# A change to a kernel

A Trainium2 kernel in raw Bass. Each change is traced through the code before it is run; then its result is given, and at the end why.

## The inputs

From the reference program:

~~~python
D_MODEL = 1024
BATCH = 1
SEQ = 256
DEPTH = 4
MEM_LEN = 256
N_MIXERS = 3
MIX_W = 3 * D_MODEL // 4
XATTN_HEADS = 4
XATTN_W = D_MODEL - MIX_W
XATTN_HD = XATTN_W // XATTN_HEADS
DA_HD = 64
DA_HEADS = MIX_W // (2 * DA_HD)
Q_BLOCK = 128
N_BUCKETS = 32
MAX_DISTANCE = 128
HG_DK = 128
HG_HEADS = MIX_W // HG_DK
HG_DV = MIX_W // HG_HEADS
HG_CHUNK = 64
CONV_W = 3
D_FF = ((8 * D_MODEL // 3 + 255) // 256) * 256
LN_EPS = 1e-5
ALPHA = (2 * DEPTH) ** 0.25
BETA = (8 * DEPTH) ** -0.25
N_ATTN = (DEPTH + 2) // 3
N_HGRN = (DEPTH + 1) // 3
N_CONV = DEPTH // 3
ATTN_IN = 3 * MIX_W + XATTN_W
HGRN_IN = 5 * MIX_W + XATTN_W
CONV_IN = 3 * MIX_W + XATTN_W
kernel_name = 'hybrid_diffattn_hgrn2_shortconv_encoder'
_drawn_inputs = setup_inputs
def setup_inputs(seed: int = 0) -> dict:
    key = jax.random.key(seed)
    ks = jax.random.split(key, 18)
    def nrm(k, shape, scale):
        return jax.random.normal(k, shape, jnp.float32) * scale
    return {
        'x': nrm(ks[0], (BATCH, SEQ, D_MODEL), 1.0),
        'mem': nrm(ks[1], (BATCH, MEM_LEN, D_MODEL), 1.0),
        'rel_bias': nrm(ks[2], (N_BUCKETS, DA_HEADS), 0.5),
        'attn_w_in': nrm(ks[3], (N_ATTN, D_MODEL, ATTN_IN), D_MODEL ** -0.5),
        'attn_lambda': nrm(ks[4], (N_ATTN, 4, DA_HD), 0.1),
        'attn_subln': 1.0 + nrm(ks[5], (N_ATTN, 2 * DA_HD), 0.02),
        'hgrn_w_in': nrm(ks[6], (N_HGRN, D_MODEL, HGRN_IN), D_MODEL ** -0.5),
        'hgrn_lower_bound': 1.0 + nrm(ks[7], (DEPTH, 2, MIX_W), 0.1),
        'hgrn_norm': 1.0 + nrm(ks[8], (N_HGRN, MIX_W), 0.02),
        'conv_w_in': nrm(ks[9], (N_CONV, D_MODEL, CONV_IN), D_MODEL ** -0.5),
        'conv_w': nrm(ks[10], (N_CONV, CONV_W, MIX_W), CONV_W ** -0.5),
        'mem_w_kv': nrm(ks[11], (DEPTH, D_MODEL, 2 * XATTN_W), D_MODEL ** -0.5),
        'w_o': nrm(ks[12], (DEPTH, D_MODEL, D_MODEL), BETA * D_MODEL ** -0.5),
        'ln_gain': 1.0 + nrm(ks[13], (DEPTH, 2, D_MODEL), 0.02),
        'ln_bias': nrm(ks[14], (DEPTH, 2, D_MODEL), 0.02),
        'ffn_w_up': nrm(ks[15], (DEPTH, D_MODEL, 2 * D_FF), D_MODEL ** -0.5),
        'ffn_conv': nrm(ks[16], (DEPTH, CONV_W, 2 * D_FF), CONV_W ** -0.5),
        'ffn_w_down': nrm(ks[17], (DEPTH, D_FF, D_MODEL), BETA * D_FF ** -0.5),
    }
def setup_inputs(seed=0):
    import zlib
    import numpy as np
    out = dict(_drawn_inputs(seed))
    spreads = {}
    factors = {'attn_subln': 8.0, 'hgrn_lower_bound': 8.0, 'hgrn_norm': 25.421}
    for name, (base, spread) in spreads.items():
        noise = np.random.default_rng([zlib.crc32(name.encode()), seed]).standard_normal(out[name].shape)
        drawn = base * np.exp(spread * noise) if base else spread * noise
        out[name] = __import__('jax').numpy.asarray(drawn.astype(out[name].dtype))
    for name, factor in factors.items():
        out[name] = (out[name] * factor).astype(out[name].dtype)
    return out
~~~

## The kernel

This version passes the check below. Parts that the changes do not touch are left out, as marked.

~~~python
import math
from contextlib import ExitStack
import numpy as np
import concourse.bass as bass
from concourse import mybir
P = 128
SEQ = 256
D = 1024
KT = D // P
TT = SEQ // P
DEPTH = 4
MIX = 768
HEADS = MIX // P
PAIRS = HEADS // 2
XH = 4
XHD = 64
XW = XH * XHD
HD = 64
NB = 32
MAXD = 128
DFF = 2816
GROUPS = DFF // (2 * P)
UPT = 2 * DFF // P
EPS = 1e-5
ALPHA = (2 * DEPTH) ** 0.25
UNIT = 8 * P
WARM_UP = 2
WARM_X = (2, 3)
WARM_NORM = 6
RAW, SPLIT, AHEAD = 5, 5, 4
LEVELS = 8
ALU = mybir.AluOpType
ACT = mybir.ActivationFunctionType
F32 = mybir.dt.float32
F32R = mybir.dt.float32r
U8 = mybir.dt.uint8
AX = mybir.AxisListType.X
def layer_kind(layer):
    return ("attn", "hgrn", "conv")[layer % 3]
def make_schedule():
    chunks, items = [], []
    def split_units(u):
        items.extend([("hi", u), ("lo", u)])
    late = []
    LATER = {"UA": "taps", "UB": "taps", "FF": "gates", "FB": "gates", "HQ": "queries"}
    def chunk(form, role, layer, index, between=(), after=(), held=False):
        c = len(chunks)
        chunks.append((form, role, layer, index))
        split_units(2 * c + AHEAD)
        items.append(("half", c, 0))
        items.extend(between)
        items.extend(late)
        late.clear()
        if role in LATER:
            late.append((LATER[role], c))
        if not held:
            split_units(2 * c + 1 + AHEAD)
        items.append(("half", c, 1))
        items.extend(after)
    items.append(("turn", "x", 0))
    split_units(0)
    items.append(("turn", "x", 1))
    for u in range(1, AHEAD):
        split_units(u)
    norms = 0
    for layer in range(DEPTH):
        kind = layer_kind(layer)
        it = lambda name, *a: (name, layer, *a)
        chunk("F", "XQ", layer, 0)
        if layer == 0:
            items.extend([("bias_rows",), ("turn", "mem", 0)])
        if kind == "attn":
            order = [("F", "QK", h) for h in range(HEADS)] + [("T", "V", p) for p in range(PAIRS)]
            at = {0: [it("xlog", 0)], 1: [it("xexp", 0)], 2: [it("xprob", 0), it("xlog", 1)],
                  3: [it("xexp", 1), it("log", 0)], 4: [it("exp", 0), it("xprob", 1)],
# ... lines 76 to 96 left out
        else:
            order = []
            for p in range(PAIRS):
                order += [("F", "FF", p), ("F", "FB", p), ("F", "HQ", p)]
            order += [("T", "HV", p) for p in range(PAIRS)]
            order += [("F", "HG", p) for p in range(PAIRS)]
            at = {0: [it("xlog", 0), it("xexp", 0), it("xlog", 1), it("xexp", 1)], 1: [it("xprob", 0), it("xprob", 1)],
                  4: [it("xturn", 0)], 5: [it("xpv", 0)], 6: [it("xturn", 1)], 7: [it("xpv", 1)]}
            at[26], at[28] = [("seed", 2 * layer, 0)], [("seed", 2 * layer, 1)]
            for p, first in enumerate((7, 14, 21)):
                for n in range(LEVELS + 1):
                    at.setdefault(first + n, []).append(it("level", p, n))
                    if n + 1 < LEVELS:
                        at[first + n].append(it("keys", p, n + 1))
            for h, more in {20: [it("hpv", 0)], 22: [it("ms", 0)], 23: [it("tok", 0)], 24: [it("hpv", 1)],
                            25: [it("ms", 1)], 26: [it("scale", 0), it("tok", 1)], 29: [it("scale", 1)], 30: [it("hpv", 2)],
                            31: [it("ms", 2)], 32: [it("tok", 2)], 33: [it("scale", 2)]}.items():
                at.setdefault(h, []).extend(more)
        order += [("O", "WO", (n, pair)) for n, pair in enumerate((3, 0, 1))]
        for n, (form, role, index) in enumerate(order):
            chunk(form, role, layer, index, between=at.get(2 * n, []), after=at.get(2 * n + 1, []),
                  held=role == "WO" and index[0] == 2)
        def close(form, role, index, following):
            nonlocal norms
            c, m = len(chunks), norms
            chunks.append((form, role, layer, index))
            last = m == 2 * DEPTH - 1
            items.extend([("half", c, 0), ("stats", m, 0), ("hi", 2 * c - 1 + AHEAD), ("half", c, 1)])
            items.extend([("norm", m, 0), ("lo", 2 * c - 1 + AHEAD), ("hi", 2 * c + AHEAD)])
            items.append(("stats", m, 1))
            items.extend([("norm", m, 1), ("turn", m, 0)] if following else [("norm", m, 1)] if last else
# ... lines 128 to 158 left out
    return chunks, [i for i in items if i[0] not in ("hi", "lo") or i[1] < units]
def trunk_kernel(nc, stream, x, mem, rel_bias, ln, lam, subln, lower, hnorm, cconv, fconv,
                 ident_c, onehot_c, masks_c, out):
    chunks, items = make_schedule()
    nchunks = len(chunks)
    n_last_o = {layer: None for layer in range(DEPTH)}
    proj_ord = {}
# ... lines 166 to 170 left out
    for c, (form, role, layer, index) in enumerate(chunks):
        role_ord[c] = seen.get(role, 0)
        seen[role] = role_ord[c] + 1
    sig_ord = {c: n for n, c in enumerate(c for c, ch in enumerate(chunks) if ch[1] in ("FF", "FB", "HQ", "HG"))}
    value_ord = {}
    for c, (form, role, layer, index) in enumerate(chunks):
        if role in ("V", "HV"):
# ... lines 178 to 180 left out
    for pos, item in enumerate(items):
# ... lines 182 to 192 left out
    EARLY_TURN = (2 * DEPTH - 2, 1)
# ... lines 194 to 198 left out
    for pos, item in enumerate(items):
# ... lines 200 to 206 left out
        elif name in ("turn", "xturn"):
# ... lines 208 to 210 left out
        elif name in ("turnw", "bias_rows"):
# ... lines 212 to 214 left out
        elif name in ("scale", "hpv") and layer_kind(item[1]) == "hgrn":
            banks = (1 - level_bank,)
        elif name in ("xpv", "scale", "hpv") or (name == "pv" and item[2] % 2 == 0):
# ... lines 218 to 229 left out
    with ExitStack() as ctx:
        def sb(name, shape, dt=F32):
            return ctx.enter_context(nc.sbuf_tensor(name, shape, dt))
        def sem(name):
            return ctx.enter_context(nc.semaphore(name))
        PAIR = [ctx.enter_context(nc.psum_tensor(f"pair{b}", [P, 2, 512], F32)) for b in range(2)]
        PROJ, SIDE = [t[:, 0, :] for t in PAIR], [t[:, 1, :] for t in PAIR]
        ACC = [ctx.enter_context(nc.psum_tensor(f"acc{b}", [P, 512], F32)) for b in range(4)]
# ... lines 238 to 254 left out
        with ExitStack() as place:
            def here(name, shape, dt=F32):
                return place.enter_context(nc.sbuf_tensor(name, shape, dt))
            prob = here("prob", [P, 2, 2, 2, SEQ])
            xprobT = here("xprobT", [P, 2, 2, SEQ])
        with ExitStack() as place:
            gate = here("gate", [P, PAIRS, 512])
            OD = here("od", [P, PAIRS, 2, 2, P])
# ... lines 263 to 286 left out
        qd = sb("qd", [P, 2, HEADS, SEQ])
        ke = sb("ke", [P, 2, HEADS, SEQ])
        tot = sb("tot", [P, 2, HEADS * SEQ])
        QD, KE, TOT = [[t[:, d] for d in range(2)] for t in (qd, ke, tot)]
        q0 = sb("q0", [P, HEADS, SEQ])
        ksum = sb("ksum", [P, HEADS, SEQ])
        DG = sb("dg", [P, PAIRS, 2, 2, P])
        with ExitStack() as place:
            zeros = here("zeros", [P, 512])
        sig = sb("sig", [P, 2, 512])
# ... lines 297 to 323 left out
        def level_keys(p):
            return ex[:].rearrange("p a b c s -> p (a b c s)")[:, p * 512:(p + 1) * 512]
        def crossed(of, lower, start, count, b):
            other = HEADS * SEQ
            return bass.AP(tensor=of, offset=lower * other + start,
                           ap=[[2 * other, P], [2 * b, count // (2 * b)], [b + (1 - 2 * lower) * other, 2], [1, b]])
        def block_parts(of, p, b, upper, count):
            other = HEADS * SEQ
            return bass.AP(tensor=of, offset=2 * p * SEQ + upper * b,
                           ap=[[2 * other, P], [other + (1 - 2 * upper) * b, 2], [2 * b, SEQ // b],
                               [1 if count else 0, b]])
        def head_out(layer, p):
            return QD[0][:, 2 * p:2 * p + 2, :].rearrange("p h s -> p (h s)") if layer == 1 else a_out[:, p, :]
        def head_sq(layer, p):
            return QD[1][:, 2 * p:2 * p + 2, :].rearrange("p h s -> p (h s)") if layer == 1 else a_sq[:, p, :]
# ... lines 339 to 356 left out
        scale_done, scale_hi, scale_read, mix_ready, xmix_ready = sem("scale_done"), sem("scale_hi"), sem("scale_read"), sem("mix_ready"), sem("xmix_ready")
        lower_out, hid_ready, cv_ready, conv_ready, silu_ready, g_ready = sem("lower_out"), sem("hid_ready"), sem("cv_ready"), sem("conv_ready"), sem("silu_ready"), sem("g_ready")
        var_ready, rstd_ready, x_ready = sem("var_ready"), sem("rstd_ready"), sem("x_ready")
        sig_ready, sig_used, off_ready = sem("sig_ready"), sem("sig_used"), sem("off_ready")
        level_done = [sem(f"level_done{p}") for p in range(PAIRS)]
        level_read = [sem(f"level_read{p}") for p in range(PAIRS)]
        fw_ready = [sem(f"fw_ready{p}") for p in range(PAIRS)]
# ... lines 364 to 367 left out
        scratch = nc.dram_tensor("bias_scratch", [HEADS, 512], F32, kind="Internal").ap()
# ... lines 369 to 373 left out
        SMALL = 16 * (len(small) - 2 + 1)
        def first_of(layer, roles):
            return next(c for c, ch in enumerate(chunks) if ch[2] == layer and ch[1] in roles)
        load_gains = {}
        for layer in range(DEPTH):
            load_gains[first_of(layer, ("XQ",)) + 8] = 2 * layer
            load_gains[first_of(layer, ("UA",)) + 8] = 2 * layer + 1
        def act_of(form, role, layer, index):
            if role in ("KM", "VM"):
                return [lambda k, s: memT_hi[:, k, s], lambda k, s: memT_lo[:, k, s]]
            if role == "WO":
                return [lambda k, s: mixT_hi[:, 2 * index[1] + k, s], lambda k, s: mixT_lo[:, 2 * index[1] + k, s]]
            if role == "DN":
                g = index[1] % 2
                return [lambda k, s: gT_hi[:, g, k, s], lambda k, s: gT_lo[:, g, k, s]]
            return [lambda k, s: xT_hi[:, k, s], lambda k, s: xT_lo[:, k, s]]
        def norms_before(layer, role):
            return 2 * layer + (1 if role in ("UA", "UB") else 0)
        def proj_read(n):
            c = proj_chunk[n]
            form, role, layer, index = chunks[c]
            u = role_ord[c]
            return {"XQ": lambda: (xq_ready, u + 1), "KM": lambda: (km_ready, u + 1), "VM": lambda: (vm_ready, u + 1),
                    "QK": lambda: (qk_ready, u + 1), "V": lambda: (v_ready, value_ord[layer, index] + 1),
                    "HV": lambda: (v_ready, value_ord[layer, index] + 1),
                    "UA": lambda: (hid_ready, 2 * u + 1), "UB": lambda: (hid_ready, 2 * u + 2),
                    "FF": lambda: (sig_ready, sig_ord[c] + 1), "FB": lambda: (sig_ready, sig_ord[c] + 1),
                    "HQ": lambda: (sig_used, sig_ord[c] + 1), "HG": lambda: (sig_used, sig_ord[c] + 1),
                    "CG": lambda: (prod_ready, u + 1), "CB": lambda: (gb_read, u + 1)}[role]()
        def logits_read(n):
            return (exp_ready if logit_name[n] == "xlog" else max_ready), n + 1
# ... lines 405 to 421 left out
        def scale_hi_count(layer, p):
            return sum(1 for i in items if i[0] == "scale" and layer_kind(i[1]) == "attn" and i[1:] <= (layer, p))
        def x_count(m, t, h):
            return 2 * (TT * m + t) + h + 1
        def side_bank(pos, k=0):
            return SIDE[side_ord[pos, k][0]]
        def turn_bank(pos, b):
            return ACC[b] if items[pos][1:] == EARLY_TURN else side_bank(pos, b)
# ... lines 430 to 436 left out
            def load_unit(u):
                sp.dma_start(raw[:, u % RAW, :], stream[u // 2, :, (u % 2) * UNIT:(u % 2 + 1) * UNIT]).then_inc(
                    raw_landed[u % RAW], 16)
# ... lines 440 to 445 left out
            def load_small(n):
                if n < len(small):
                    dst, src = small[n]
                    sp.dma_start(dst[:], src).then_inc(small_landed, 16)
                elif n == len(small):
                    sp.dma_start(lam_w[:], bass.AP(tensor=lam.tensor, offset=0, ap=[[0, P], [1, 2 * 4 * HD]])).then_inc(
                        small_landed, 16)
            def load_bias():
                sp.dma_start(bias[:], bass.AP(tensor=scratch.tensor, offset=1,
                                              ap=[[1, P], [512, HEADS], [1, 384]])).then_inc(bias_landed, 16)
# ... lines 456 to 482 left out
        def _(pe):
            def side(pos, k=0):
                b, n = side_ord[pos, k]
                if n:
                    pe.wait_ge(*side_read(b, n - 1))
                return SIDE[b]
            def logits_banks(pos):
                n = logit_ord[pos]
                if n >= 2:
                    pe.wait_ge(*logits_read(n - 2))
                return ACC[2 * (n % 2)], ACC[2 * (n % 2) + 1]
            def half(c, i, pos, begun=False):
# ... lines 495 to 501 left out
                if i == 0:
                    if role in ("KM", "VM"):
                        pe.wait_ge(turn_lo, 8)
                    elif role == "WO":
# ... lines 506 to 508 left out
                        else:
                            pe.wait_ge(mix_ready, PAIRS * layer + index[1] + 1)
                    elif role == "DN":
                        pe.wait_ge(g_ready, GROUPS * layer + index[1] + 1)
# ... lines 513 to 574 left out
                else:
                    def add(c, ks, t, h):
                        b_hi, b_lo = act_of(*chunks[c])
                        n, tok, dst, at = chunks[c][3][0], slice(t * P, (t + 1) * P), ACC[2 * t + h][:], slice(h * 512, h * 512 + 512)
                        for k in ks:
                            slot = (2 * c + k) % SPLIT
                            end = n == chunks_of_sum - 1 and k == 1
                            pe.matmul(dst, b_hi(k, tok), w_hi[:, slot, at], start=False, stop=False, skip_group_check=True)
                            pe.matmul(dst, b_hi(k, tok), w_lo[:, slot, at], start=False, stop=False, skip_group_check=True)
                            last = pe.matmul(dst, b_lo(k, tok), w_hi[:, slot, at], start=False, stop=end, skip_group_check=True)
                        return last
                    if final and i == 0:
                        add(c, (0, 1), 0, 0).then_inc(acc_done, 1)
                        add(c, (0, 1), 0, 1).then_inc(acc_done, 1)
                        return
                    if final:
                        for k in range(2):
                            add(c - 1, (k,), 1, 0)
                            add(c - 1, (k,), 1, 1).then_inc(unit_done, 1)
                        add(c, (0, 1), 1, 0).then_inc(acc_done, 1)
                        add(c, (0, 1), 1, 1).then_inc(unit_done, 2)
                        return
                    for t in ([0] if held else [0, 1]):
# ... lines 598 to 606 left out
            def idle_work(count):
                for _ in range(count):
                    pe.matmul(ACC[0][:], zeros[:, 0:P], zeros[:], start=True, stop=True)
            pe.wait_ge(consts_ready, 3)
            idle_work(WARM_UP)
            for pos, item in enumerate(items):
# ... lines 613 to 731 left out
                elif name == "scale":
                    layer, p = item[1:]
                    pe.wait_ge(tok_ready, ordinal[pos] + 1)
                    bank = side(pos)
                    for j in range(4):
                        at = slice(j * P, (j + 1) * P)
                        last = pe.transpose(bank[:, at], head_out(layer, p)[:, at], ident[:])
                    last.then_inc(scale_done, 1)
                elif name == "level":
                    layer, p, n = item[1:]
                    bank = side(pos)
                    pe.wait_ge(fw_ready[p], max(1, 2 * n - 1))
                    if 1 <= n < LEVELS:
                        pe.wait_ge(keys_ready[p], n)
                    b = 0 if n == 0 else 2 ** (n - 1)
                    for i in range(2):
                        h = 2 * p + i
                        for k in range(TT):
                            col = (i * 2 + k) * P
                            keys = slice(k * P, (k + 1) * P)
                            if n == 0:
                                last = pe.matmul(bank[:, col:col + P], ksum[:, h, keys], q0[:, h, keys],
                                                 start=True, stop=True)
                            elif n < LEVELS:
                                last = pe.matmul(bank[:, col:col + P].rearrange("p (n two b) -> p n two b", two=2, b=b),
                                                 level_keys(p)[:, col:col + P], crossed(qd, 1, 2 * p * SEQ + col, P, b),
                                                 start=True, stop=True)
                            else:
# ... lines 760 to 764 left out
        def _(act):
            def round_unit(u):
                act.wait_ge(raw_landed[u % RAW], 16 * (u // RAW + 1))
                if u >= SPLIT:
                    act.wait_ge(unit_done, u - SPLIT + 1)
                nc.scalar.activation(w_hi[:, u % SPLIT, :], raw[:, u % RAW, :], ACT.Copy).then_inc(hi_ready, 1)
            def post(c):
                form, role, layer, index = chunks[c]
                if form == "O":
                    return
                n = proj_ord[c]
                bank, u = PROJ[n % 2], role_ord[c]
                if role != "CB":
                    act.wait_ge(unit_done, 2 * c + 2)
                if role == "XQ":
                    nc.scalar.activation(xq[:], bank[:].rearrange("p (a s) -> p a s", a=2), ACT.Copy,
                                         scale=XHD ** -0.5).then_inc(xq_ready, 1)
                elif role == "KM":
                    nc.scalar.activation(km[:], bank[:].rearrange("p (a s) -> p a s", a=2), ACT.Copy).then_inc(km_ready, 1)
                elif role == "VM":
                    nc.scalar.activation(vm[:], bank[:].rearrange("p (a s) -> p a s", a=2), ACT.Copy).then_inc(vm_ready, 1)
                elif role == "QK":
                    if u >= 2:
                        act.wait_ge(logits_done, head_logit[u - 2] + 1)
                    nc.scalar.activation(qk[:, u % 2, 0, :], bank[:, 0:SEQ], ACT.Copy, scale=HD ** -0.5)
                    nc.scalar.activation(qk[:, u % 2, 1, :], bank[:, SEQ:512], ACT.Copy).then_inc(qk_ready, 1)
                elif role in ("V", "HV"):
                    nc.scalar.activation(v_tok[:, :, index * 256:(index + 1) * 256],
                                         bank[:].rearrange("p (a s) -> p a s", a=2), ACT.Copy).then_inc(v_ready, 1)
                elif role in ("UA", "UB"):
                    w = 0 if role == "UA" else 1
                    m = GROUPS * layer + index
                    if m >= 1:
                        act.wait_ge(conv_ready, 2 * (m - 1) + w + 1)
                    nc.scalar.activation(hid[:, w], PAIR[n % 2][:, :, SEQ:512], ACT.Copy).then_inc(lower_out, 1)
                elif role in ("FF", "FB"):
                    m = sig_ord[c]
                    if m >= 1:
                        act.wait_ge(sig_used, m)
                    nc.scalar.activation(sig[:, 0, :], bank[:], ACT.Sigmoid, scale=-1.0)
                    nc.scalar.activation(sig[:, 1, :], bank[:], ACT.Sigmoid).then_inc(sig_ready, 1)
                elif role in ("HQ", "HG"):
                    m = sig_ord[c]
                    if m >= 1:
                        act.wait_ge(sig_used, m)
                    nc.scalar.activation(sig[:, 0, :], bank[:], ACT.Sigmoid).then_inc(sig_ready, 1)
                elif role == "CG":
                    if u >= 1:
                        act.wait_ge(prod_ready, u)
                    nc.scalar.activation(hid[:, 0, 0, :], bank[:, SEQ:512], ACT.Copy).then_inc(h_ready, 1)
            def gates(c):
                form, role, layer, index = chunks[c]
                m = sig_ord[c]
                d = 0 if role == "FF" else 1
                if index == 0:
                    act.wait_ge(x_ready, x_count(2 * layer - 1, 1, 1))
                act.wait_ge(sig_ready, m + 1)
                for i in range(2):
                    h, s = 2 * index + i, slice(i * SEQ, (i + 1) * SEQ)
                    w = slice(d * HEADS + h, d * HEADS + h + 1)
                    nc.scalar.activation(KE[d][:, h, :], sig[:, 0, s], ACT.Copy, scale=one_lb[:, w])
                    last = nc.scalar.activation(TOT[d][:, h * SEQ:(h + 1) * SEQ], sig[:, 1, s], ACT.Identity,
                                                bias=lb[:, w], scale=one_lb[:, w])
                last.then_inc(sig_used, 1)
            def middle_taps(c):
                form, role, layer, index = chunks[c]
# ... lines 831 to 848 left out
            for pos, item in enumerate(items):
# ... lines 850 to 916 left out
                elif (name == "pv" and item[2] % 2) or name == "hpv":
# ... lines 918 to 921 left out
                    for j in range(4):
                        at = slice(j * P, (j + 1) * P)
                        last = nc.scalar.activation(head_sq(item[1], p)[:, at], bank[:, at], ACT.Square,
                                                    accum_out=ms_sum[:, p, j:j + 1])
                    last.then_inc(sq_ready, 1)
                elif name == "scale" and layer_kind(item[1]) == "attn":
                    layer, p = item[1:]
                    act.wait_ge(scale_done, ordinal[pos] + 1)
                    nc.scalar.activation(mixT_hi[:, 2 * p:2 * p + 2, :], side_bank(pos)[:].rearrange("p (a s) -> p a s", a=2),
                                         ACT.Copy, scale=sub_gain[:, min(layer, 1):min(layer, 1) + 1]).then_inc(scale_hi, 1)
                elif name == "keys":
                    p, n = item[2], item[3]
                    b = 2 ** (n - 1)
                    act.wait_ge(fw_ready[p], max(1, 2 * n - 2))
                    nc.scalar.activation(level_keys(p).rearrange("p (n two b) -> p n two b", two=2, b=b),
                                         crossed(ke, 0, 2 * p * SEQ, 512, b), ACT.Copy).then_inc(keys_ready[p], 1)
                elif name == "level" and item[3] == LEVELS:
                    p = item[2]
                    act.wait_ge(level_done[p], LEVELS + 1)
                    nc.scalar.activation(OD[:, p], side_bank(pos)[:].rearrange(
                        "p (i k s) -> p i k s", i=2, k=2), ACT.Copy).then_inc(off_ready, 1)
        @block.vector
        def _(dve):
            v = nc.vector
            steps = [0]
            def link(ins):
                steps[0] += 1
                ins.then_inc(dve_step, 1)
                dve.wait_ge(dve_step, steps[0])
            def lo_unit(u):
                dve.wait_ge(hi_ready, u + 1)
                if u >= SPLIT:
                    dve.wait_ge(unit_done, u - SPLIT + 1)
                v.tensor_tensor(w_lo[:, u % SPLIT, :], raw[:, u % RAW, :], w_hi[:, u % SPLIT, :].bitcast(F32),
                                ALU.subtract).then_inc(lo_ready, 1)
            def split(hi, lo, src, done):
                link(v.tensor_copy(hi, src))
                v.tensor_tensor(lo, src, hi.bitcast(F32), ALU.subtract).then_inc(done, 1)
            def taps(dst, src, weights):
                for i in range(len(dst)):
                    last = v.scalar_tensor_tensor(dst[i][:, 1:SEQ], src[i][:, 0:SEQ - 1], weights(0, i),
                                                  dst[i][:, 1:SEQ], ALU.mult, ALU.add)
                link(last)
                for i in range(len(dst)):
                    last = v.scalar_tensor_tensor(dst[i][:, 0:SEQ - 1], src[i][:, 1:SEQ], weights(2, i),
                                                  dst[i][:, 0:SEQ - 1], ALU.mult, ALU.add)
                return last
            def two(ap):
                return ap.rearrange("p (a s) -> p a s", a=2)
            def post(c):
                form, role, layer, index = chunks[c]
                if form == "O":
                    return
                bank, u = PROJ[proj_ord[c] % 2], role_ord[c]
                if role in ("UA", "UB"):
                    w, m = (0, u) if role == "UA" else (1, u)
                    dve.wait_ge(lower_out, 2 * m + w + 1)
                    v.tensor_tensor(hid[:, w], PAIR[proj_ord[c] % 2][:, :, 0:SEQ], hid[:, w], ALU.add).then_inc(
                        hid_ready, 1)
                elif role == "HQ":
                    p = index
                    mine = slice(2 * p, 2 * p + 2)
                    dve.wait_ge(sig_ready, sig_ord[c] + 1)
                    v.scalar_tensor_tensor(q0[:, mine, :], two(bank[:]), P ** -0.5, two(sig[:, 0, :]), ALU.mult,
                                           ALU.mult).then_inc(sig_used, 1)
                elif role == "HG":
                    dve.wait_ge(sig_ready, sig_ord[c] + 1)
                    v.tensor_tensor(gate[:, index, :], bank[:], sig[:, 0, :], ALU.mult).then_inc(sig_used, 1)
                elif role == "CG":
                    dve.wait_ge(h_ready, u + 1)
                    v.tensor_tensor(hid[:, 1, 0, :], bank[:, 0:SEQ], hid[:, 0, 0, :], ALU.mult).then_inc(prod_ready, 1)
                    dve.wait_ge(prod_ready, u + 1)
                    link(v.tensor_scalar(cv[:, 0, index % 2, :], hid[:, 1, 0, :], cconv_w[:, 1, index:index + 1], None,
                                         ALU.mult))
                    link(taps([cv[:, 0, index % 2, :]], [hid[:, 1, 0, :]], lambda k, i: cconv_w[:, k, index:index + 1]))
                elif role == "CB":
                    dve.wait_ge(unit_done, 2 * c + 2)
                    dve.wait_ge(mix_ready, PAIRS * layer + index)
                    v.tensor_tensor(two(mixed[:]), two(bank[:]), cv[:, 0], ALU.mult).then_inc(gb_read, 1)
                    dve.wait_ge(gb_read, u + 1)
                    mine = slice(2 * index, 2 * index + 2)
                    split(mixT_hi[:, mine, :], mixT_lo[:, mine, :], two(mixed[:]), mix_ready)
            def queries(c):
                p = chunks[c][3]
                mine = slice(2 * p, 2 * p + 2)
                dve.wait_ge(sig_used, sig_ord[c] + 1)
                for d in range(2):
                    v.tensor_tensor(QD[d][:, mine, :], q0[:, mine, :], two(TOT[d][:, 512 * p:512 * p + 512]), ALU.mult)
                v.tensor_tensor(ksum[:, mine, :], KE[0][:, mine, :], KE[1][:, mine, :], ALU.add).then_inc(
                    fw_ready[p], 1)
            def outer_taps(c):
                form, role, layer, index = chunks[c]
                u = role_ord[c]
                w, m = (0, u) if role == "UA" else (1, u)
                dve.wait_ge(cv_ready, 2 * m + w + 1)
                first = w * DFF // P + 2 * index
                taps([cv[:, w, i, :] for i in range(2)], [hid[:, w, i, :] for i in range(2)],
                     lambda k, i: fconv_w[:, layer, k, first + i:first + i + 1]).then_inc(conv_ready, 1)
                if w == 1:
                    dve.wait_ge(conv_ready, 2 * m + 2)
                    dve.wait_ge(silu_ready, m + 1)
                    if m >= 1:
                        dve.wait_ge(g_ready, m)
                    link(v.tensor_tensor(gated[:], sil[:], cv[:, 1], ALU.mult))
                    if index >= 2:
                        dve.wait_ge(unit_done, 2 * down_chunk[layer, index - 2] + 2)
                    split(gT_hi[:, index % 2], gT_lo[:, index % 2], gated[:], g_ready)
            def grow_blocks(p, n):
                b = 2 ** (n - 1)
                def parts(of, upper, count):
                    return block_parts(of, p, b, upper, count)
                dve.wait_ge(fw_ready[p], 2 * n - 1)
                v.tensor_tensor(parts(ke, 0, b), parts(ke, 0, b), parts(tot, 1, 0), ALU.mult).then_inc(fw_ready[p], 1)
                link(v.tensor_tensor(parts(qd, 1, b), parts(qd, 1, b), parts(tot, 0, 0), ALU.mult))
                whole = bass.AP(tensor=tot, offset=2 * p * SEQ, ap=[[2 * HEADS * SEQ, P], [HEADS * SEQ, 2], [2 * b, SEQ // b]])
                lower = bass.AP(tensor=tot, offset=2 * p * SEQ + b, ap=[[2 * HEADS * SEQ, P], [HEADS * SEQ, 2], [2 * b, SEQ // b]])
                v.tensor_tensor(whole, whole, lower, ALU.mult).then_inc(fw_ready[p], 1)
            def prepare():
                dve.wait_ge(small_landed, SMALL)
                v.tensor_copy(masks[:], masks_in[:])
                for j in range(2):
                    for k in range(2):
                        last = v.tensor_tensor_reduce(lam_prod[:, j, k, :], lam_w[:, j, 2 * k, :], lam_w[:, j, 2 * k + 1, :], 1.0,
                                                      0.0, ALU.mult, ALU.add, lam_dot[:, j, k:k + 1])
                last.then_inc(lam_dots, 1)
                link(v.tensor_tensor(lb_max[:], lower_w[:, 0, :], lower_w[:, 1, :], ALU.max))
                for k in range(2, DEPTH):
                    link(v.tensor_tensor(lb_max[:], lb_max[:], lower_w[:, k, :], ALU.max))
                for k in range(DEPTH):
                    last = v.tensor_tensor(lower_w[:, k, :], lower_w[:, k, :], lb_max[:], ALU.subtract)
                last.then_inc(lb_diff, 1)
                dve.wait_ge(lam_exps, 1)
                for j, layer in enumerate(k for k in range(DEPTH) if layer_kind(k) == "attn"):
                    lam_init = 0.8 - 0.6 * math.exp(-0.3 * layer)
                    v.scalar_tensor_tensor(minus_lam[:, j:j + 1], lam_exp[:, j, 1:2], -lam_init, lam_exp[:, j, 0:1],
                                           ALU.add, ALU.subtract)
                    link(v.tensor_scalar(sub_gain[:, j:j + 1], subln_w[:, j:j + 1], 1.0 - lam_init, None, ALU.mult))
                dve.wait_ge(lb_exp, 1)
                link(v.tensor_tensor(one_lb[:], lower_w[:, 0, :], lower_w[:, 2, :], ALU.add))
                link(v.tensor_tensor(one_lb[:], one_lb[:], lower_w[:, 3, :], ALU.add))
                link(v.tensor_tensor(lb_max[:], one_lb[:], lower_w[:, 1, :], ALU.add))
                link(v.reciprocal(lb_max[:], lb_max[:]))
                v.tensor_tensor(lb[:], lower_w[:, 1, :], lb_max[:], ALU.mult)
                link(v.tensor_tensor(one_lb[:], one_lb[:], lb_max[:], ALU.mult))
            v.memset(ones_col[:], 1.0).then_inc(consts_ready, 1)
            v.memset(minus_half[:], -0.5).then_inc(consts_ready, 1)
            v.memset(zeros[:], 0.0).then_inc(consts_ready, 1)
            for pos, item in enumerate(items):
                name = item[0]
                if name == "lo":
                    lo_unit(item[1])
                elif name == "half" and item[2] == 1:
                    post(item[1])
                elif name == "taps":
                    outer_taps(item[1])
                elif name == "queries":
                    queries(item[1])
                elif name == "prepare":
                    prepare()
                elif name == "turn":
                    what, t = item[1], item[2]
                    n = ordinal[pos]
                    hi, lo = (memT_hi, memT_lo) if what == "mem" else (xT_hi, xT_lo)
                    for b in range(2):
                        at = (slice(None), slice(4 * b, 4 * b + 4), slice(t * P, (t + 1) * P))
                        dve.wait_ge(turn_hi, 2 * n + b + 1)
                        v.tensor_tensor(lo[at], turn_bank(pos, b)[:].rearrange("p (k s) -> p k s", k=4),
                                        hi[at].bitcast(F32), ALU.subtract).then_inc(turn_lo, 1)
                elif name == "stats":
                    m, t = item[1], item[2]
# ... lines 1092 to 1098 left out
                    link(v.bn_aggr(mean_var[:, t, :], stats[:, t].rearrange("p a b -> p (a b)")))
                    v.tensor_scalar(var_eps[:, t:t + 1], mean_var[:, t, 1:2], EPS, None, ALU.add).then_inc(var_ready, 1)
                elif name == "norm":
                    m, t = item[1], item[2]
                    dve.wait_ge(gains_landed, 16 * (m + 1))
                    def centre(h):
                        at = slice(h * 512, (h + 1) * 512)
                        link(v.scalar_tensor_tensor(y_tok[:, t, at], ACC[2 * t + h][:], mean_var[:, t, 0:1], gains[:, 0, at],
                                                    ALU.subtract, ALU.mult))
                    def scale(h):
                        at = slice(h * 512, (h + 1) * 512)
                        v.scalar_tensor_tensor(x_tok[:, t, at], y_tok[:, t, at], rstd[:, t:t + 1], gains[:, 1, at],
                                               ALU.mult, ALU.add).then_inc(x_ready, 1)
                    centre(0)
                    dve.wait_ge(rstd_ready, TT * m + t + 1)
# ... lines 1114 to 1116 left out
                elif name in ("xlog", "log"):
# ... lines 1118 to 1132 left out
                    link(last)
                    v.tensor_scalar(neg_max[:, s, :], row_max[:, s, :], -1.0, None, ALU.mult).then_inc(max_ready, 1)
                elif name in ("xprob", "prob"):
                    n = prob_ord[pos]
# ... lines 1137 to 1144 left out
                    if name == "xprob":
                        link(v.reciprocal(row_inv[:, s, :], row_sum[:, s, :]))
                        v.tensor_tensor(prob[:, s].rearrange("p i t s -> p (i t) s"),
                                        ex[:, s].rearrange("p i t s -> p (i t) s"),
                                        row_inv[:, s, :].rearrange("p (j one) -> p j one", one=1).broadcast_to([P, 4, SEQ]),
                                        ALU.mult).then_inc(xprob_ready, 1)
                    else:
                        link(v.reciprocal(row_inv[:, s, :], row_sum[:, s, :]))
# ... lines 1153 to 1166 left out
                elif name == "ms":
                    p = item[2]
                    dve.wait_ge(sq_ready, ordinal[pos] + 1)
                    v.tensor_scalar(ms_eps[:, p, :], ms_sum[:, p, :], 1.0 / P, EPS, ALU.mult, ALU.add).then_inc(
                        ms_eps_ready, 1)
                elif name == "tok":
# ... lines 1173 to 1175 left out
                    v.tensor_tensor(rows, rows, ms_r[:, p, :].rearrange("p (j one) -> p j one", one=1).broadcast_to([P, 4, P]),
                                    ALU.mult).then_inc(tok_ready, 1)
                elif name == "scale":
                    layer, p = item[1:]
                    dve.wait_ge(scale_done, ordinal[pos] + 1)
                    bank = side_bank(pos)
                    if layer_kind(layer) == "attn":
                        dve.wait_ge(scale_hi, scale_hi_count(layer, p))
                        gain = sub_gain[:, min(layer, 1):min(layer, 1) + 1]
                        at = slice(2 * p, 2 * p + 2)
                        v.scalar_tensor_tensor(mixT_lo[:, at, :], two(bank[:]), gain, mixT_hi[:, at, :].bitcast(F32),
                                               ALU.mult, ALU.subtract).then_inc(mix_ready, 1)
                    else:
                        dve.wait_ge(mix_ready, PAIRS * layer + p)
                        for i in range(2):
                            s = slice(i * SEQ, (i + 1) * SEQ)
                            h = 2 * p + i
                            last = v.scalar_tensor_tensor(mixed[:, s], bank[:, s], hnorm_w[:, h:h + 1], gate[:, p, s],
                                                          ALU.mult, ALU.mult)
                        last.then_inc(scale_read, 1)
                        dve.wait_ge(scale_read, p + 1)
                        split(mixT_hi[:, 2 * p:2 * p + 2, :], mixT_lo[:, 2 * p:2 * p + 2, :], two(mixed[:]), mix_ready)
                elif name == "level":
                    p, n = item[2], item[3]
# ... lines 1200 to 1212 left out
        def _(pool):
            steps = [0]
            def link(ins):
                steps[0] += 1
                ins.then_inc(pool_step, 1)
                pool.wait_ge(pool_step, steps[0])
# ... lines 1219 to 1232 left out
    chunks, _ = make_schedule()
    stream = np.empty((len(chunks), P, 2 * UNIT), np.float32)
    def tiles(w, cols):
        for i, col in enumerate(cols):
            yield i, w[:, col:col + P].reshape(KT, P, P).transpose(1, 0, 2).reshape(P, KT * P)
    for c, (form, role, layer, index) in enumerate(chunks):
# ... lines 1239 to 1272 left out
    return np.eye(P, dtype=np.float32), onehot, masks
def kernel(**inputs):
# ... lines 1275 to 1292 left out
    args = {k[3:]: nc.dram_tensor(k, v.shape, mybir.dt.from_np(v.dtype), kind="ExternalInput").ap()
            for k, v in arrays.items()}
    out = nc.dram_tensor("out_0", (1, SEQ, D), F32, kind="ExternalOutput").ap()
# ... lines 1296 to 1299 left out
~~~

## The check

Each version is built for the chip and then run in the instruction-level simulator with its race detector on. The run must end, and the outputs must be finite and agree with the reference within bounds. A version can fail by a data race, a semaphore race, a deadlock, NaN or inf, wrong values, a read of memory that it has not written, or a refusal by the build. The simulator fills memory that was never written with NaN and refuses most reads of bytes that still belong to an earlier tile.

## Change 1, to the kernel above

~~~diff
--- before.py
+++ after.py
@@ -39,15 +39,22 @@
     return ("attn", "hgrn", "conv")[layer % 3]
 def make_schedule():
     chunks, items = [], []
+    rounded = set()
+    def round_early(u):
+        rounded.add(u)
+        items.append(("hi", u))
     def split_units(u):
-        items.extend([("hi", u), ("lo", u)])
+        items.extend([("lo", u)] if u in rounded else [("hi", u), ("lo", u)])
     late = []
-    LATER = {"UA": "taps", "UB": "taps", "FF": "gates", "FB": "gates", "HQ": "queries"}
+    LATER = {"UA": "taps", "UB": "taps"}
     def chunk(form, role, layer, index, between=(), after=(), held=False):
         c = len(chunks)
         chunks.append((form, role, layer, index))
+        levels = role in ("FF", "FB", "HQ", "HV", "HG")
         split_units(2 * c + AHEAD)
         items.append(("half", c, 0))
+        if levels:
+            round_early(2 * c + 1 + AHEAD)
         items.extend(between)
         items.extend(late)
         late.clear()
@@ -56,6 +63,8 @@
         if not held:
             split_units(2 * c + 1 + AHEAD)
         items.append(("half", c, 1))
+        if levels:
+            round_early(2 * c + 2 + AHEAD)
         items.extend(after)
     items.append(("turn", "x", 0))
     split_units(0)
@@ -108,6 +117,14 @@
                     at.setdefault(first + n, []).append(it("level", p, n))
                     if n + 1 < LEVELS:
                         at[first + n].append(it("keys", p, n + 1))
+            for p in range(PAIRS):
+                c = len(chunks) + 3 * p
+                at.setdefault(6 * p + 2, []).append(("gates", c))
+                at.setdefault(6 * p + 4, []).append(("gates", c + 1))
+                at.setdefault(6 * p + 5, []).append(it("sums", p))
+                at.setdefault(6 * p + 6, []).extend([("q0", c + 2), it("queries", p, 0)])
+                at.setdefault(6 * p + 7, []).insert(len(at[6 * p + 7]) if p else 0, it("queries", p, 1))
+                at.setdefault(2 * (4 * PAIRS + p) + 2, []).append(("outgate", len(chunks) + 4 * PAIRS + p))
             for h, more in {20: [it("hpv", 0)], 22: [it("ms", 0)], 23: [it("tok", 0)], 24: [it("hpv", 1)],
                             25: [it("ms", 1)], 26: [it("scale", 0), it("tok", 1)], 29: [it("scale", 1)], 30: [it("hpv", 2)],
                             31: [it("ms", 2)], 32: [it("tok", 2)], 33: [it("scale", 2)]}.items():
@@ -740,7 +757,7 @@
                 elif name == "level":
                     layer, p, n = item[1:]
                     bank = side(pos)
-                    pe.wait_ge(fw_ready[p], max(1, 2 * n - 1))
+                    pe.wait_ge(fw_ready[p], max(3, 3 * n - 1))
                     if 1 <= n < LEVELS:
                         pe.wait_ge(keys_ready[p], n)
                     b = 0 if n == 0 else 2 ** (n - 1)
@@ -932,7 +949,7 @@
                 elif name == "keys":
                     p, n = item[2], item[3]
                     b = 2 ** (n - 1)
-                    act.wait_ge(fw_ready[p], max(1, 2 * n - 2))
+                    act.wait_ge(fw_ready[p], max(3, 3 * n - 2))
                     nc.scalar.activation(level_keys(p).rearrange("p (n two b) -> p n two b", two=2, b=b),
                                          crossed(ke, 0, 2 * p * SEQ, 512, b), ACT.Copy).then_inc(keys_ready[p], 1)
                 elif name == "level" and item[3] == LEVELS:
@@ -978,15 +995,6 @@
                     dve.wait_ge(lower_out, 2 * m + w + 1)
                     v.tensor_tensor(hid[:, w], PAIR[proj_ord[c] % 2][:, :, 0:SEQ], hid[:, w], ALU.add).then_inc(
                         hid_ready, 1)
-                elif role == "HQ":
-                    p = index
-                    mine = slice(2 * p, 2 * p + 2)
-                    dve.wait_ge(sig_ready, sig_ord[c] + 1)
-                    v.scalar_tensor_tensor(q0[:, mine, :], two(bank[:]), P ** -0.5, two(sig[:, 0, :]), ALU.mult,
-                                           ALU.mult).then_inc(sig_used, 1)
-                elif role == "HG":
-                    dve.wait_ge(sig_ready, sig_ord[c] + 1)
-                    v.tensor_tensor(gate[:, index, :], bank[:], sig[:, 0, :], ALU.mult).then_inc(sig_used, 1)
                 elif role == "CG":
                     dve.wait_ge(h_ready, u + 1)
                     v.tensor_tensor(hid[:, 1, 0, :], bank[:, 0:SEQ], hid[:, 0, 0, :], ALU.mult).then_inc(prod_ready, 1)
@@ -1001,13 +1009,22 @@
                     dve.wait_ge(gb_read, u + 1)
                     mine = slice(2 * index, 2 * index + 2)
                     split(mixT_hi[:, mine, :], mixT_lo[:, mine, :], two(mixed[:]), mix_ready)
-            def queries(c):
-                p = chunks[c][3]
+            def first_queries(c):
+                p, bank = chunks[c][3], PROJ[proj_ord[c] % 2]
+                dve.wait_ge(sig_ready, sig_ord[c] + 1)
+                v.scalar_tensor_tensor(q0[:, 2 * p:2 * p + 2, :], two(bank[:]), P ** -0.5, two(sig[:, 0, :]), ALU.mult,
+                                       ALU.mult).then_inc(sig_used, 1)
+            def outgate(c):
+                dve.wait_ge(sig_ready, sig_ord[c] + 1)
+                v.tensor_tensor(gate[:, chunks[c][3], :], PROJ[proj_ord[c] % 2][:], sig[:, 0, :], ALU.mult).then_inc(sig_used, 1)
+            def key_sums(layer, p):
                 mine = slice(2 * p, 2 * p + 2)
-                dve.wait_ge(sig_used, sig_ord[c] + 1)
-                for d in range(2):
-                    v.tensor_tensor(QD[d][:, mine, :], q0[:, mine, :], two(TOT[d][:, 512 * p:512 * p + 512]), ALU.mult)
-                v.tensor_tensor(ksum[:, mine, :], KE[0][:, mine, :], KE[1][:, mine, :], ALU.add).then_inc(
+                dve.wait_ge(sig_used, sig_ord[first_of(layer, ("FF",)) + 3 * p + 1] + 1)
+                v.tensor_tensor(ksum[:, mine, :], KE[0][:, mine, :], KE[1][:, mine, :], ALU.add).then_inc(fw_ready[p], 1)
+            def queries(layer, p, d):
+                mine = slice(2 * p, 2 * p + 2)
+                dve.wait_ge(sig_used, sig_ord[first_of(layer, ("FF",)) + 3 * p + 2] + 1)
+                v.tensor_tensor(QD[d][:, mine, :], q0[:, mine, :], two(TOT[d][:, 512 * p:512 * p + 512]), ALU.mult).then_inc(
                     fw_ready[p], 1)
             def outer_taps(c):
                 form, role, layer, index = chunks[c]
@@ -1030,9 +1047,10 @@
                 b = 2 ** (n - 1)
                 def parts(of, upper, count):
                     return block_parts(of, p, b, upper, count)
-                dve.wait_ge(fw_ready[p], 2 * n - 1)
+                dve.wait_ge(fw_ready[p], 3 * n)
                 v.tensor_tensor(parts(ke, 0, b), parts(ke, 0, b), parts(tot, 1, 0), ALU.mult).then_inc(fw_ready[p], 1)
-                link(v.tensor_tensor(parts(qd, 1, b), parts(qd, 1, b), parts(tot, 0, 0), ALU.mult))
+                v.tensor_tensor(parts(qd, 1, b), parts(qd, 1, b), parts(tot, 0, 0), ALU.mult).then_inc(fw_ready[p], 1)
+                dve.wait_ge(fw_ready[p], 3 * n + 2)
                 whole = bass.AP(tensor=tot, offset=2 * p * SEQ, ap=[[2 * HEADS * SEQ, P], [HEADS * SEQ, 2], [2 * b, SEQ // b]])
                 lower = bass.AP(tensor=tot, offset=2 * p * SEQ + b, ap=[[2 * HEADS * SEQ, P], [HEADS * SEQ, 2], [2 * b, SEQ // b]])
                 v.tensor_tensor(whole, whole, lower, ALU.mult).then_inc(fw_ready[p], 1)
@@ -1074,8 +1092,14 @@
                     post(item[1])
                 elif name == "taps":
                     outer_taps(item[1])
+                elif name == "q0":
+                    first_queries(item[1])
+                elif name == "sums":
+                    key_sums(*item[1:])
                 elif name == "queries":
-                    queries(item[1])
+                    queries(*item[1:])
+                elif name == "outgate":
+                    outgate(item[1])
                 elif name == "prepare":
                     prepare()
                 elif name == "turn":
@@ -1187,6 +1211,7 @@
                                                ALU.mult, ALU.subtract).then_inc(mix_ready, 1)
                     else:
                         dve.wait_ge(mix_ready, PAIRS * layer + p)
+                        dve.wait_ge(sig_used, sig_ord[first_of(layer, ("HG",)) + p] + 1)
                         for i in range(2):
                             s = slice(i * SEQ, (i + 1) * SEQ)
                             h = 2 * p + i
~~~

### Trace

1. The diff, in order.
- `make_schedule`: `round_early(u)` emits `("hi", u)` ahead of its `lo`; `split_units` then emits only `lo`. It touches `raw`, `w_hi`, `hi_ready`, `unit_done`.
- `LATER` loses FF, FB and HQ. `chunk` rounds units 2c+5 and 2c+6 early for the five gated-recurrence roles.
- New `at` entries: `gates`, `sums`, `q0`, `queries` (twice), `outgate`.
- PE `level` waits `max(3, 3n-1)`; ACT `keys` waits `max(3, 3n-2)`, both on `fw_ready[p]`.
- DVE `post` loses HQ and HG. Four functions write `q0`, `gate`, `ksum`, `QD`, incrementing `sig_used` or `fw_ready[p]`.
- `grow_blocks`: three increments of `fw_ready[p]` instead of two plus a `link`.
- DVE dispatch for the new names; `scale` gains a `sig_used` wait.

2. Rounding order. For chunk c, the first call emits hi and lo of 2c+4, or only lo if already rounded. After `half(c,0)` comes hi(2c+5), then the between items, lo(2c+5), `half(c,1)`, hi(2c+6). The next chunk calls `split_units(2c+6)` and emits lo. With c = first FF = f: hi 2f+4, 2f+5, 2f+6, 2f+7, ... stays ascending. At the last HG chunk, hi(2c+6) is early and the following WO chunk calls `split_units(2(c+1)+4)`, the same unit, giving only lo. No unit is rounded twice or skipped, so `dve.wait_ge(hi_ready, u + 1)` still names the right unit.

3. Can the early hi block ACT for ever? hi(2c+5) waits `unit_done` at 2c+5-5+1 = 2c+1, the completion of `half(c,0)`, which PE meets earlier in the item list. hi(2c+6) waits 2c+2, met by `half(c,1)`, and ACT's `post(c)` waits for that same value in any case. The slots: 2c+5 reuses the slot of 2c, 2c+6 that of 2c+1; both units are finished by those waits, so the overwrite of `w_hi` is ordered. The raw slot of 2c+6 was unit 2c+1's, whose lo stands at least a chunk earlier. The SP loop that issues loads is left out; its trigger is not guessed.

4. Chunk numbers. At the `at` code only XQ of this layer has been appended by the printed lines, so `len(chunks)` = f, and c = f+3p is FF p, c+1 FB p, c+2 HQ p. `4 * PAIRS` = 12 is the first HG position (9 gate and query chunks, 3 HV). Entry 2n lies between chunk n's halves; 2n+1 lies after it. For p=0: gates at 2 and 4, sums at 5, q0 and queries 0 at 6, queries 1 at 7. For p=1: 8, 10, 11, 12, 13. For p=2: 14, 16, 17, 18, 19. Outgates: 26, 28, 30.

5. Does each `queries` precede its level? The levels start at 7, 14 and 21. For p=0, both meet at 7; `insert(0, ...)` puts `queries` first. For p=1 and 2, entries 13 and 19 already hold other pairs' levels, and appending is early enough for 14 and 21. `at[26], at[28] = ...` assigns before the outgates are added, so nothing is overwritten.

6. `sig` hand-off. sig_ord runs FF0=0, FB0=1, HQ0=2, FF1=3, up to HQ2=8, HG0..2=9..11. ACT `post` of m waits `sig_used` >= m; the consumer waits `sig_ready` >= m+1 and then raises `sig_used` to m+1. Middle trip: FF1's post at `half(f+3,1)` wants 3, raised by q0 of HQ0 at entry 6, between that chunk's halves. HG0's post wants 9, raised by q0 at entry 18. HG1 wants 10 from entry 26, HG2 wants 11 from entry 28. Each precedes its waiter. Is a `sig_used` wait open to mixed increments by ACT and DVE? The next producer cannot write before the preceding count is reached, so increments are serial; that closes the semaphore question.

7. PSUM lifetime. HQ and HG banks are now read one chunk later. `proj_read` returns `(sig_used, sig_ord[c] + 1)` for both, now raised by `first_queries` and `outgate`. Chunk c's bank parity is next used at c+2 while the read is between c+1's halves, so PE can wait without a cycle. The PE wait itself is inside the partly omitted `half`. ACT reads this bank only before `sig_ready`, so ACT and DVE do not meet in it; ACT's next projection bank is the other of the two `PAIR` projections. After HG2 come WO chunks, which write ACC.

8. Producers of new reads. `key_sums` waits FB's count: for p=0, 2. FF's count 1 is behind it, so both `KE` halves by ACT are complete. `queries` waits HQ's count, 3, covering `q0` and both `TOT` writes. Each operation writes distinct `QD[d]` or `ksum`. Shapes are `[P,2,256]` from `two` of 512 columns, unchanged. DVE reads one PSUM tensor in `first_queries` and one in `outgate`, within the limit of one that the Trainium skill's PSUM page gives.

9. `fw_ready` counts. Sums give 1, queries 0 gives 2, queries 1 gives 3.
- grow 1: waits 3; ke makes 4, qd 5, waits 5, tot makes 6.
- grow 4: waits 12; 13, 14, waits 14, then 15.
- grow 7: waits 21; 22, 23, then 24.
PE level 0 and 1 wait 3; level 5 waits 14, qd after grow 4; level 8 waits 23, qd after grow 7. Keys 1 waits 3; keys 5 waits 13, ke after grow 4; keys 7 waits 19, ke after grow 6. All match what the instructions read.

10. Could qd's increment stand in for ke's at keys 5? Both are DVE instructions on one semaphore with no wait between. The Trainium skill's PSUM page calls the VectorE queue strict FIFO, so the increments come in order. The stale-data warning of the VectorE page concerns a same-engine read after write: ke and qd write different tensors and read `tot` only, and the `tot` rewrite waits for 3n+2. The next grow waits for 3n+3, so `tot` is visible. Closed.

11. PE no longer waits for the `tot` rewrite. Level matmuls read `ksum`, `q0`, `level_keys` and `qd`; the last level's body is left out, though its operands would come from `ke` and `qd`, both complete at 23. The overwrite of ke or qd under a reading PE is held by the left-out DVE `level` lines, which the change does not touch.

12. `gate` shares its place with `prob`. Its first write moves from after HG0's first half to entry 26, still behind `sig_ready`, for which ACT waited `unit_done` of the HG0 chunk; PE's transposes of `prob` at entries 4 and 6 precede that. The reader: scale 0 at 26 stands after outgate in that list (the dictionary loop runs later), scale 1 at 29 after 28, scale 2 at 33 after 30. The new wait `sig_used` >= 10, 11, 12 makes the DVE read of `gate` safe. No wait precedes its own producer.

13. Leftovers. `first_of` is defined before the DVE block; only layer 1 is of this kind, so `fw_ready` needs no second-layer offset. Dropping one `link` leaves `steps` consistent, since it is counted at each call. ACT's `gates` item keeps the form `("gates", c)`. `level_keys` overlays `ex`: keys 1 of p=0 still waits for a DVE increment issued after both xprobs at entry 1.

14. Weighing. The counts, item order and lifetimes all close on printed lines. The riskiest new access is DVE's late read of the HQ and HG banks and of `sig`, closed by `act.wait_ge(sig_used, m)` and by `proj_read`'s `sig_used` pair. The remaining doubt is the left-out level and SP lines. The forecast is a pass.

Verdict before the run: it passes the check (chance of passing: 88 in 100).

### Result

The version passed the check. It also gave the right result on a Trainium2 chip.

## Why change 1 passed

A near version failed with a data race:

~~~text
RaceCondition: Single-core race (core 0)
READ(gate) without proper synchronization with prior op WRITE(gate) which is DVE instruction #577, but this READ is only synchronized with DVE instructions through #574.
Prior Instruction I-13430 : DVE TensorTensor wait:S[sig_ready]>=10 out=[dt.float32@gate_set:[[1536, 128], [1, 512]]] in=[dt.float32@pair1_set:[[1024, 128], [1, 512]], dt.float32@sig_set:[[1024, 128], [1, 512]]] op=AluOpType.mult  update:S[sig_used]++1
[cut]
~~~

From that version to this one:

~~~diff
--- before.py
+++ after.py
@@ -1212,4 +1212,5 @@
                     else:
                         dve.wait_ge(mix_ready, PAIRS * layer + p)
+                        dve.wait_ge(sig_used, sig_ord[first_of(layer, ("HG",)) + p] + 1)
                         for i in range(2):
                             s = slice(i * SEQ, (i + 1) * SEQ)
~~~

The tightest spot is `gate`. The change takes its write out of `post` and puts it in `outgate`, which is appended to entry 26 for the first pair. In that list the `level` item of the last pair stands before `outgate`, and `scale` 0 directly after it. DVE therefore writes `gate[:, 0]` and reads it back at once.

The added `dve.wait_ge(sig_used, sig_ord[first_of(layer, ("HG",)) + p] + 1)` asks for 10, 11 and 12, exactly what the three `outgate` writes raise.

The near version lacks only that line. Its message names DVE #577, waiting `sig_ready` >= 10 and raising `sig_used`, which is `outgate` of the first pair. The read was ordered only through #574.

In the earlier passing kernel the write came after HG0's second half, before entry 25. The `link` in `grow_blocks` for that entry's level then most likely covered it; its DVE call is left out.

The rule comes from the message and the Trainium skill's VectorE page: program order and the DRAIN do not make a same-engine read-after-write safe. The near version on a chip: not run.

The level waits hold by the recounted `fw_ready` values, 3 before grow 1 and three more per level.

The trace in hindsight. The forecast was right. Step 12 decided it, with the new `sig_used` wait at 10, 11 and 12, although step 14 ranked the late bank reads as riskiest.

Step 10 is false in "read `tot` only": the two operations also read `parts(ke, 0, b)` and `parts(qd, 1, b)` in place, ordered by the wait for 3n. Step 12 is false in "from after HG0's first half": the old `post` ran at `item[2] == 1`, after HG0's second half and before entry 25. That gap is what the move removed.

Steps 3, 7 and 11 leaned in part on left-out lines (SP loads, PE's bank wait, the DVE level lines). The pass settles those doubts for this build.

To carry over. When a DVE write is moved closer to a DVE read of the same buffer, list the waits that used to stand between them, and check that a wait or an explicit drain that covers the write remains before the read.
